# A change to a kernel

A Trainium2 kernel in raw Bass. Each change is traced through the code before it is run; then its result is given, and at the end why.

## The inputs

From the reference program:

~~~python
D_MODEL = 1024
BATCH = 1
SEQ = 512
DEPTH = 1
HEAD_DIM = 64
DSA_HEADS = 8
DIFF_HEADS = 4
DIFF_DIM = 64
IDX_HEADS = 8
IDX_DIM = 64
TOPK_MAX = 256
D_FF = 4 * D_MODEL
ROPE_THETA = 10000.0
EPS = 1e-6
Q_BLOCK = 128
NEG = -1e30
DSA_W = DSA_HEADS * HEAD_DIM
DIFF_W = DIFF_HEADS * 2 * DIFF_DIM
MIX_W = DSA_W + DIFF_W
IN_SIZES = (DSA_W, DSA_W, DSA_W,
            IDX_HEADS * IDX_DIM, IDX_DIM, IDX_HEADS,
            DIFF_W, DIFF_W, DIFF_W)
IN_COLS = int(sum(IN_SIZES))
SPLIT_POINTS = tuple(int(v) for v in np.cumsum(IN_SIZES)[:-1])
f32 = jnp.float32
N_HEADS_ATTN = 8
N_KV_HEADS = 2
HEAD_DIM_ATTN = 64
ATTN_GROUP = N_HEADS_ATTN // N_KV_HEADS
WINDOW = 128
ATTN_BLOCK = WINDOW
N_REL_BUCKETS = 32
REL_MAX_DISTANCE = 128
N_HEADS_MLSTM = 4
HEAD_DIM_MLSTM = 128
MLSTM_CHUNK = 64
CONV_WIDTH = 5
ATTN_Q_W = N_HEADS_ATTN * HEAD_DIM_ATTN
ATTN_KV_W = N_KV_HEADS * HEAD_DIM_ATTN
MLSTM_W = N_HEADS_MLSTM * HEAD_DIM_MLSTM
MLSTM_GATE_W = 2 * 2 * N_HEADS_MLSTM
def setup_inputs(seed=0):
    out = dict(first_inputs(seed))
    for name, value in second_inputs(seed + 1).items():
        if name != "x":
            out[name + "_2"] = value
    return out
def setup_inputs(seed=0):
    import zlib
    import numpy as np
    out = dict(_drawn_inputs(seed))
    spreads = {}
    factors = {'g_post_mix': 2.721,
     'g_pre_mlp': 2.857,
     'g_post_mlp': 2.903,
     'lambda_q1': 8.0,
     'norm1_g_2': 8.0,
     'attn_q_gain_2': 8.0,
     'attn_k_gain_2': 8.0,
     'attn_sink_2': 8.0,
     'rel_bias_table_2': 2.926,
     'mlstm_conv_b_2': 64.0,
     'mlstm_out_gain_2': 8.0,
     'merge_b_2': 8.0,
     'norm2_g_2': 4.714,
     'b_router_group_2': 5.27,
     'b_router_expert_2': 7.163}
    for name, (base, spread) in spreads.items():
        noise = np.random.default_rng([zlib.crc32(name.encode()), seed]).standard_normal(out[name].shape)
        drawn = base * np.exp(spread * noise) if base else spread * noise
        out[name] = __import__('jax').numpy.asarray(drawn.astype(out[name].dtype))
    for name, factor in factors.items():
        out[name] = (out[name] * factor).astype(out[name].dtype)
    return out
~~~

## The kernel

This version passes the check below. Parts that the changes do not touch are left out, as marked.

~~~python
import math
from contextlib import ExitStack
import numpy as np
import concourse.bass as bass
from concourse import mybir
F32 = mybir.dt.float32
I32 = mybir.dt.int32
ALU = mybir.AluOpType
ACT = mybir.ActivationFunctionType
AX = mybir.AxisListType
P = 128
D = 1024
SEQ = 512
NT = SEQ // P
KT = D // P
# ... lines 16 to 25 left out
CONV = 5
DM = 128
MROWS = 36
NE, NG, EPG = 32, 4, 8
BLK = 64
NBLK = -(-SEQ // BLK)
N_SMALL = 15
MAXJOBS = 2 * SEQ // BLK
ROUND = 1.5 * 2.0 ** 23
FIXED = 3
DOUBLE_AT = (6, 12, 18, 24)
DOUBLES = len(DOUBLE_AT)
STATIC = NE + DOUBLES
BLOCKS = STATIC + MAXJOBS + 2
# ... lines 40 to 52 left out
def build(nc, io, out):
    ctx = ExitStack()
    with ctx:
        def sb(name, shape, dt=F32):
            return ctx.enter_context(nc.sbuf_tensor(name, shape, dt))
        def sem(name):
            return ctx.enter_context(nc.semaphore(name))
        ps = ctx.enter_context(nc.psum_tensor("ps", [P, 8, 512], F32))
        W = sb("W", [P, 8 * 4096 + 8 * 516])
# ... lines 62 to 65 left out
        hT = W[:, 7 * 4096:8 * 4096].rearrange("p (k t) -> p k t", k=KT)
        mix = sb("mix", [P, NT, D])
        yT = sb("yT", [P, KT, SEQ])
        cbuf = W[:, 8 * 4096:]
        stage = sb("stage", [P, 2, D])
        smb = sb("smb", [P, 4, 512])
        ptb = sb("ptb", [P, 2, 512])
        gb = sb("gb", [P, D])
        ident = sb("ident", [P, P])
        cmask = sb("cmask", [P, 512])
# ... lines 76 to 82 stand in the diff
            a = cur[0]
            cur[0] += n
            assert cur[0] <= 640
            return small[:, a:a + n]
        ss, std, rstd = col(16), col(16), col(16)
# ... lines 88 to 151 left out
        WO_FINAL = (19, 20, 21, 22)
# ... lines 153 to 169 left out
        wmask = smb[0:8, 2, :]
        bline = smb[0:8, 3, :]
        colsb = gw[3].rearrange("p (q i r) -> p q i r", q=3, i=NT)
# ... lines 173 to 180 stand in the diff
        convb = sb("convb", [P, 8])
        gateb = sb("gateb", [P, 16])
        sink = sb("sink", [P, 8])
        gqk = sb("gqk", [P, 2])
        mergeb = sb("mergeb", [P, 16])
        btab = sb("btab", [NE, 8])
# ... lines 187 to 193 stand in the diff
        lg = cbuf[:, 0:NT * (NG + NE)].rearrange("p (i c) -> p i c", i=NT)
        msel = cbuf[:, 256:256 + 3 * NT * NE].rearrange("p (q i e) -> p q i e", q=3, i=NT)
        both_rows = cbuf[:, 256 + 2 * NT * NE:256 + 3 * NT * NE]
        sums = cbuf[:, 640:640 + 4 * NE].rearrange("p (q e) -> p q e", q=4)
        third_and_pair = cbuf[:, 576:896].rearrange("p (q z) -> p q z", q=2)[:, :, 0:NE]
        r_pick = cbuf[:, 768:1024].rearrange("p (c i e) -> p c i e", c=2, i=NT)
        wpos = sb("wpos", [P, 2, NT])
        tokid = sb("tokid", [P, 2, NT])
        iot = sb("iot", [P, P])
        idcol = sb("idcol", [BLK, 4], I32)
        tables = cmask[0:1, 0:MAXJOBS + NE].bitcast(I32)
        jobs, placed = tables[:, 0:MAXJOBS], tables[:, MAXJOBS:]
        njobs = sb("njobs", [1, 1], I32)
# ... lines 207 to 209 left out
        def work(*shape):
            n = int(np.prod(shape))
            a = rcur[0]
            rcur[0] += n
            assert rcur[0] <= 1024
            v = rtw[:, a:a + n]
            names = "abc"[:len(shape)]
            if len(shape) == 1:
                return v
            return v.rearrange(f"p ({' '.join(names)}) -> p {' '.join(names)}", **dict(zip(names, shape)))
# ... lines 220 to 223 left out
        r_sel = work(NT, EPG, NG)
        r_rank = work(NT, NE)
# ... lines 226 to 241 stand in the diff
        hidT = yTw[:, 1536:1792].rearrange("p (k t) -> p k t", k=4)
        slot_weight = yTw[64:128, 3200:3200 + BLOCKS]
        sgate, hid = yTw[64:128, 1920:2432], yTw[64:128, 2688:3200]
        row_ids = small[0:BLK, cur[0]:cur[0] + BLOCKS].bitcast(I32)
        id_work = small[0:BLK, cur[0] + BLOCKS:cur[0] + 2 * BLOCKS]
# ... lines 247 to 283 left out
        turn_src, turn_done, turn_evac = sem("turn_src"), sem("turn_done"), sem("turn_evac")
# ... lines 285 to 293 left out
        y_done, x_ready = sem("y_done"), sem("x_ready")
# ... lines 295 to 312 left out
        gate_prod, gate_kept, gate_read = sem("gate_prod"), sem("gate_kept"), sem("gate_read")
# ... lines 314 to 320 stand in the diff
        wu_load = [sem(f"wu_load{s}") for s in range(3)]
# ... lines 322 to 325 left out
        EXPERT = ("xt", "xT", "gu", "silu", "hid", "ht", "hT", "down", "ys")
        ex = {n: sem(f"ex_{n}") for n in EXPERT}
# ... lines 328 to 338 left out
        for chunk, dst in ((4, qaT), (5, kaT)):
# ... lines 340 to 351 left out
        C_GATES = b + 1
# ... lines 353 to 398 left out
        M1 = units[N_UNITS1]["m"]
# ... lines 400 to 410 left out
        for half in range(2):
# ... lines 412 to 447 left out
        T_PRE, T_MIX, T_MLP, T_N1, T_BR, T_N2 = range(6)
        NORM = {T_PRE: 0, T_MLP: 1, T_N1: 2, T_N2: 3}
        def turn_bank(n, i, half):
            if n in (T_MIX, T_MLP):
                return 2 + half
            if n == T_PRE:
                return (2 * i + half) % 7
            if n == T_BR:
                return i
            return (2 * i + half) % 4
        TURNS1 = [(T_MIX, 0), (T_MIX, 1), (T_MIX, 2), (T_MLP, 0), (T_MIX, 3), (T_MLP, 1), (T_MLP, 2), (T_MLP, 3)]
        def turned_by(n, i):
            if n in (T_MIX, T_MLP):
                return 8 + sum(len(turned_halves(a)) for a, _ in TURNS1[:TURNS1.index((n, i)) + 1])
            return {T_PRE: 0, T_N1: 20, T_BR: 28, T_N2: 32}[n] + len(turned_halves(n)) * (i + 1)
# ... lines 463 to 472 left out
        def _(sp):
            for i in range(NT):
                sp.dma_start(x[:, i, :], io["x"][0, i * P:(i + 1) * P, :]).then_inc(x_load[i], 16)
            def load(c, src):
# ... lines 477 to 479 left out
                dst = kv_view(c) if c == C_GATES else ring_view(c, k, n)
# ... lines 481 to 550 left out
            sp.wait_ge(turn_evac, turned_by(T_BR, NT - 1))
# ... lines 552 to 558 left out
            sp.dma_start(views[1][1 - first], source[1 - first][1]).then_inc(loads[1 - first][1], 16)
# ... lines 560 to 569 stand in the diff
            sp.dma_start(views[2][1], source[1][2]).then_inc(wu_load[2], 16)
            sp.wait_ge(idT_done, 2)
            sp.dma_start(views[2][2], source[2][2]).then_inc(wd_load[2], 16)
            sp.wait_ge(job_ready, 1)
            for q in range(FIXED, NE):
                at = next(b for r, b in ORDER if r == q) - FIXED
                which = sp.value_load(placed[0:1, at:at + 1], min_val=0, max_val=NE - 1)
                sp.wait_ge(ex["gu"], last_of(q - 3) + 1)
                for j in range(2):
                    sp.dma_start(views[q % 3][j], source[j][which]).then_inc(loads[j][q % 3], 16)
                sp.wait_ge(ex["down"], last_of(q - 3) + 1)
# ... lines 581 to 599 left out
        def _(pool):
            step = [0]
            def then(ins):
                step[0] += 1
                ins.then_inc(zero_ready, 1)
                pool.wait_ge(zero_ready, step[0])
# ... lines 606 to 637 left out
            def gate_w_sums(c):
# ... lines 639 to 650 left out
                pool.tensor_tensor(s1_, a11, a21, ALU.subtract).then_inc(w_sums, 1)
# ... lines 652 to 664 left out
            pool.wait_ge(hsum_done, 8)
# ... lines 666 to 672 stand in the diff
            pool.wait_ge(u_done, 1)
# ... lines 674 to 676 left out
            then(pool.memset(allone, 1.0))
# ... lines 678 to 683 stand in the diff
            out_sum("M1", wo_b(0, 0), wo_b(1, 1), ALU.add)
            out_sum("M6", wo_b(0, 0), wo_b(0, 1), ALU.add)
            pool.wait_ge(ids_ready, 1)
            for s in range(2):
                pool.wait_ge(h_store[s], 16 * (NT // 2))
            def gather_tokens(s):
                pool.sem_inc(fetches, 1)
                pool.indirect_dma_start(out=xs[0:BLK, s, :], out_offset=None, in_=h_dram,
                                        in_offset=bass.IndirectOffsetOnAxis(ap=idcol[:, s:s + 1], axis=0),
                                        bounds_check=SEQ - 1, oob_is_err=False).then_inc(gather[s], 16)
            nth = [0]
            def index_column(col_, b):
                nth[0] += 1
                pool.tensor_copy(idcol[:, col_:col_ + 1], row_ids[:, b:b + 1]).then_inc(idcol_ready, 1)
# ... lines 698 to 730 left out
            with pool.If(n > 0):
                with pool.Fori(0, n) as j:
                    pool.wait_ge(ex["xt"], j + (STATIC + 2))
                    pool.tensor_copy(idcol[:, 0:1], row_ids[:, bass.ds(j + (STATIC + 2), 1)]).then_inc(idcol_ready, 1)
                    pool.wait_ge(idcol_ready, j * 2 + (base + 1))
                    gather_tokens(0)
                    pool.wait_ge(ex["ys"], j + (STATIC + 1))
                    pool.tensor_copy(idcol[:, 2:3], row_ids[:, bass.ds(j + STATIC, 1)]).then_inc(idcol_ready, 1)
# ... lines 739 to 742 left out
        def _(pe):
            free_when = {}
            def take(*banks):
                for b in banks:
                    if b in free_when:
                        pe.wait_ge(*free_when.pop(b))
            pe.wait_ge(const_ready, 2)
# ... lines 750 to 757 stand in the diff
                    else:
                        pe.wait_ge(mnorm_done, i + 1)
                    for half in turned_halves(n):
                        b = turn_bank(n, i, half)
                        take(b)
                        for k in range(4):
                            f = (4 * half + k) * P
                            t = src[:, i, f:f + P] if src is not None else stage[:, i % 2, f:f + P]
# ... lines 766 to 772 stand in the diff
                    pe.wait_ge(ring_load[c % 2], 16 * (c // 2 + 1))
                    chunk_seen[0] = c
            def group(bank, wait, value):
                take(bank)
                free_when[bank] = (wait, value)
            pe.wait_ge(x_load[1], 32)
            pe.transpose(ps[:, 7, 0:KT], vec_rows[0:KT], ident[0:KT, 0:KT]).then_inc(vecs_done, 1)
# ... lines 780 to 782 left out
            pe.transpose(ps[:, 7, P:P + N_VECS], vec_rows, ident[0:N_VECS, 0:N_VECS]).then_inc(vecs_done, 1)
            free_when[7] = (vecs_taken, 2)
            turn(T_PRE, [2, 3])
            pe.wait_ge(turn_evac, 8)
# ... lines 787 to 892 left out
            for a in range(N_STEPS + 3):
# ... lines 894 to 901 left out
                if piece(a):
                    g, part = piece(a)
# ... lines 904 to 1263 left out
            for name in WO[:6]:
                wo_product(name)
# ... lines 1266 to 1293 stand in the diff
            pe.wait_ge(masks_ready, 1)
            pe.wait_ge(sel_ready, 1)
# ... lines 1296 to 1316 stand in the diff
                ins.then_inc(ex["xt"], 1)
            wviews = [[expert_w[s][j].rearrange("p (k n) -> p k n", k=k) for j, k in enumerate((8, 8, 4))] for s in range(3)]
            def gate_up(s, w, ks=range(KT)):
# ... lines 1320 to 1323 left out
                if KT - 1 in ks:
                    ins.then_inc(ex["gu"], 1)
                return ins
            def turn_hidden():
# ... lines 1328 to 1330 left out
                ins.then_inc(ex["ht"], 1)
            def down(s):
# ... lines 1333 to 1336 left out
                ins.then_inc(ex["down"], 1)
            def turn_rows(n):
                pe.wait_ge(ex["hid"], n + 1)
                turn_hidden()
            def block_down(n):
                q, _ = ORDER[n]
                pe.wait_ge(ex["hT"], n + 1)
                pe.wait_ge(wd_load[q % 3], 16 * (q // 3 + 1))
                if n:
                    pe.wait_ge(ex["ys"], n)
# ... lines 1347 to 1353 stand in the diff
                pe.wait_ge(wg_load[q % 3], 16 * (q // 3 + 1))
                pe.wait_ge(wu_load[q % 3], 16 * (q // 3 + 1))
                if n == LAST_IN_0:
                    gate_up(s, q % 3, range(4)).then_inc(ov["half_free"], 1)
# ... lines 1358 to 1363 stand in the diff
                    block_down(n - 1)
                turn_rows(n)
            block_down(STATIC - 1)
            pe.wait_ge(job_ready, 1)
            n = pe.value_load(njobs[0:1, 0:1], min_val=0, max_val=MAXJOBS)
            with pe.If(n > 0):
                with pe.Fori(0, n) as j:
                    pe.wait_ge(ex["xT"], j + (STATIC + 1))
# ... lines 1372 to 1378 left out
                    pe.wait_ge(ex["hT"], j + (STATIC + 1))
# ... lines 1380 to 1383 left out
        def _(act):
            steps = [0]
            def then(ins):
                steps[0] += 1
                ins.then_inc(ac, 1)
                act.wait_ge(ac, steps[0])
# ... lines 1390 to 1392 left out
            def norm(n, i):
                q = 4 * NORM[n] + i
                if n == T_PRE:
                    act.wait_ge(x_load[i], 32 if i == 1 else 16)
                else:
                    act.wait_ge(x_ready, WO_FINAL[i] if n == T_N2 else {T_MLP: 0, T_N1: 4}[n] + i + 1)
                sumsq(scratch if n == T_MLP else ptb[:, :, :], x[:, i, :].rearrange("p (a b) -> p a b", a=2), ss[:, q:q + 1], sumsq_done, q + 1)
                act.activation(std[:, q:q + 1], ss[:, q:q + 1], ACT.Sqrt, bias=epsc[:, 0:1], scale=1.0 / D
                               ).then_inc(std_done, 1)
# ... lines 1402 to 1417 left out
            for name, pattern in VECS[1:]:
                src = io[name][0].rearrange(pattern, p=P)
# ... lines 1420 to 1434 left out
            def dense1(g):
                kind, _, _, dst = G1[g]
# ... lines 1437 to 1539 left out
            def dense(n):
# ... lines 1541 to 1544 left out
                src = ps[:, bank, :]
# ... lines 1546 to 1676 left out
            for c in (2, 3):
# ... lines 1678 to 1680 left out
                gate_sigmoids(c, False)
# ... lines 1682 to 1688 stand in the diff
            def take_half(i, half):
                act.wait_ge(turn_done, turned_by(T_N2, i) - 1 + half)
                act.activation(hT[:, 4 * half:4 * half + 4, i * P:(i + 1) * P],
                               ps[:, turn_bank(T_N2, i, half), :].rearrange("p (k t) -> p k t", k=4), ACT.Copy
# ... lines 1693 to 1726 stand in the diff
            def rows(n, s):
                act.wait_ge(ex["down"], n)
                act.activation(ys[0:64, s, 0:512], ps[0:64, 4, :], ACT.Copy)
                act.activation(ys[0:64, s, 512:1024], ps[64:128, 4, :], ACT.Copy).then_inc(ex["ys"], 1)
# ... lines 1731 to 1736 stand in the diff
                    rows(n, (n - 1) % 2)
            act.wait_ge(job_ready, 1)
# ... lines 1739 to 1745 left out
        def _(dve):
            steps = [0]
            def then(ins):
                steps[0] += 1
                ins.then_inc(dv, 1)
                dve.wait_ge(dv, steps[0])
            def bc(col_, n):
                return col_.unsqueeze(len(col_.shape)).broadcast_to(list(col_.shape) + [n])
            turned = [0]
            def take_turned(n, i, halves=None, taken=1):
                for half in halves or turned_halves(n):
                    g = turned[0]
                    turned[0] += 1
                    dve.wait_ge(turn_done, g + 1)
                    src = ps[:, turn_bank(n, i, half), :].rearrange("p (k t) -> p k t", k=4)
                    dst = (yT if n == T_BR else hT)[:, 4 * half:4 * half + 4, i * P:(i + 1) * P]
                    if n == T_BR:
                        then(dve.tensor_tensor(dst, src, bc(gcol[:, 4, 4:8], P), ALU.mult))
                        dve.tensor_tensor(dst, dst, sigT[:, :, i * P:(i + 1) * P], ALU.mult).then_inc(turn_evac, 1)
                    else:
                        gi = {T_PRE: 0, T_MIX: 1, T_MLP: 2, T_N1: 3}[n]
                        dve.tensor_tensor(dst, src, bc(gcol[:, gi, 4 * half:4 * half + 4], P), ALU.mult
                                          ).then_inc(turn_evac, taken)
            def norm_stage(n, i):
                q = 4 * NORM[n] + i
# ... lines 1771 to 1779 stand in the diff
                                             in1=gb[:, :].rearrange("p (q k) -> p q k", k=KT),
# ... lines 1781 to 1784 left out
            def norm(n):
                for a in range(NT + 1):
                    if a < NT:
                        norm_stage(n, a)
                    if a >= 1:
                        take_turned(n, a - 1)
            def add_normed(e, n, i):
# ... lines 1792 to 1801 left out
                dve.tensor_tensor(x[:, i, :], x[:, i, :], st, ALU.add).then_inc(x_ready, 1)
            dve.wait_ge(const_ready, 2)
            dve.wait_ge(vecs_done, 1)
            dve.tensor_copy(gcol[:, 0, :], ps[:, 7, 0:8]).then_inc(vecs_taken, 1)
# ... lines 1806 to 1813 left out
            for i in (2, 3):
                take_turned(T_PRE, i, range(1), 2)
# ... lines 1816 to 1822 stand in the diff
            dve.wait_ge(vecs_taken, 2)
# ... lines 1824 to 1828 left out
            dve.sem_inc(lam_dot, 1)
# ... lines 1830 to 1843 left out
            def dense1(g):
                kind, _, _, dst = G1[g]
# ... lines 1846 to 2046 left out
            s1, acc, both, spare = (smb[:, n, :] for n in range(4))
# ... lines 2048 to 2263 left out
            def head_sum(r):
# ... lines 2265 to 2273 left out
                for b_ in range(2):
                    dst = mix[:, 2 * b_:2 * b_ + 2, at]
# ... lines 2276 to 2363 left out
            def wo_post(name, t):
                n = WO.index(name)
                dve.wait_ge(y_done, 16 + 2 * n + t + 1)
                if n:
                    dve.wait_ge(x_ready, 8 + 2 * (n - 1) + t + 1)
                for pair, half, op in goes_to[name]:
                    at = x[:, 2 * pair + t, half * 512:(half + 1) * 512]
                    ins = dve.tensor_tensor(at, at, ps[:, wo_bank[name] + t, :], op)
                ins.then_inc(x_ready, 1)
            for name in WO[:5]:
                for t in range(2):
# ... lines 2375 to 2386 stand in the diff
            dve.tensor_scalar(block_start, iot[:, 0:BLOCKS], float(BLK), None, ALU.mult)
            then(dve.tensor_scalar(r_place, iot[:, 0:8], -64.0, None, ALU.add))
# ... lines 2389 to 2395 stand in the diff
                then(dve.tensor_reduce(out_max, vals, AX.X, ALU.max))
                then(dve.tensor_tensor(eq, vals, bc(out_max, n), ALU.is_equal))
# ... lines 2398 to 2402 left out
            dve.tensor_tensor(r_gd, gl, bc(r_gm, NG), ALU.subtract).then_inc(r_exp, 1)
# ... lines 2404 to 2408 left out
            dve.wait_ge(route_act, 5)
            dve.tensor_tensor(r_dv, r_v2, r_v1, ALU.subtract).then_inc(r_exp, 1)
# ... lines 2411 to 2415 left out
            both = msel[:, 2, :, :]
            dve.tensor_tensor(both, msel[:, 0, :, :], msel[:, 1, :, :], ALU.add).then_inc(sel_ready, 1)
# ... lines 2418 to 2421 left out
            dve.wait_ge(route_act, 6)
# ... lines 2423 to 2426 left out
            then(dve.tensor_tensor(wpos[:, 0, :], r_low, r_gm, ALU.mult))
# ... lines 2428 to 2433 stand in the diff
            then(dve.tensor_reduce(r_ov, more, AX.X, ALU.add))
            rest = slice(FIXED, NE)
            then(dve.tensor_scalar(r_one, r_ov[:, rest], 1.0, None, ALU.is_equal))
            then(dve.tensor_tensor_scan(r_ord, allone[:, rest], r_one, 0.0, ALU.mult, ALU.add))
# ... lines 2438 to 2454 stand in the diff
                                          in1=ranks, op0=ALU.mult, op1=ALU.add))
            then(dve.scalar_tensor_tensor(out=over, in0=ranks, scalar=float(BLK),
# ... lines 2457 to 2464 left out
            for c in range(2):
                four = slice(NT * c, NT * (c + 1))
# ... lines 2467 to 2504 stand in the diff
                    ins = dve.tensor_copy(xsT[:, s, 4 * half:4 * half + 4, :],
                                          ps[:, half, 0:4 * 96].rearrange("p (k t) -> p k t", k=4)[:, :, 0:BLK])
                ins.then_inc(ex["xT"], 1)
# ... lines 2508 to 2524 stand in the diff
                with dve.Fori(0, n) as j:
# ... lines 2526 to 2548 left out
def kernel(**inputs):
# ... lines 2550 to 2552 left out
    arrays, io = {}, {}
    given = {name: np.ascontiguousarray(inputs[name]) for name in _INS}
    for name, a in {**given, **shape_constants()}.items():
        arrays[f"in_{name}"] = a
        io[name] = nc.dram_tensor(f"in_{name}", a.shape, mybir.dt.from_np(a.dtype), kind="ExternalInput").ap()
# ... lines 2558 to 2561 left out
~~~

## The check

Each version is built for the chip and then run in the instruction-level simulator with its race detector on. The run must end, and the outputs must be finite and agree with the reference within bounds. A version can fail by a data race, a semaphore race, a deadlock, NaN or inf, wrong values, a read of memory that it has not written, or a refusal by the build. The simulator fills memory that was never written with NaN and refuses most reads of bytes that still belong to an earlier tile. The race detector takes semaphore waits and drains, with what follows from them, as order. Queue order serves between TensorE's matmuls and transposes, except in the row-tile case below; on another engine it does not order a compute instruction's write after an earlier compute instruction's read, whatever the distance. It also counts as data races, when nothing orders them, two engines on one PSUM bank and 32-partition quadrant, reads included; two matmuls from different row tiles of one tiling mode into one bank and quadrant; and two Pool instructions in which different Q7 cores both read or both write the same 16 partitions, the cores being counted from each operand's start partition. A wait on an engine's compute instruction covers its earlier compute instructions. Most reads of SBUF or PSUM bytes last written under another tensor's name are refused, padding included.

## Change 1, to the kernel above

~~~diff
--- before.py
+++ after.py
@@ -76,7 +76,7 @@
         fmask = sb("fmask", [P, P])
         rope = yT[:, 0:2, :]
         ones = sb("ones", [P, P])
-        gcol = sb("gcol", [P, 6, 8])
+        gcol = sb("gcol", [P, 7, 8])
         small = sb("small", [P, 640])
         cur = [0]
         def col(n):
@@ -173,8 +173,8 @@
         COL_ROWS = (0, 1, 3)
         VECS = (("g_pre_mix", "(k p) -> k p"), ("g_pre_mlp", "(k p) -> k p"), ("norm1_g_2", "(k p) -> k p"),
                 ("mlstm_out_gain_2", "h p -> h p"), ("g_diff_sub", "(k p) -> k p"), ("mlstm_conv_b_2", "(k p) -> k p"),
-                ("merge_b_2", "(k p) -> k p"), ("mlstm_conv_w_2", "w (k p) -> (w k) p"))
-        N_VECS = 3 * KT + 4 + 1 + 8 + 16 + 8 * CONV
+                ("merge_b_2", "(k p) -> k p"), ("mlstm_conv_w_2", "w (k p) -> (w k) p"), ("norm2_g_2", "(k p) -> k p"))
+        N_VECS = 3 * KT + 4 + 1 + 8 + 16 + 8 * CONV + KT
         vec_rows = mix[0:N_VECS, 1, 0:P]
         mden = sb("mden", [P, 4, 4])
         convw = sb("convw", [P, 8, CONV])
@@ -187,7 +187,7 @@
         yTw = yT[:, :, :].rearrange("p a b -> p (a b)")
         late = 3456
         wr = smb[:, 0, 0:KT * (NG + NE)].rearrange("p (k e) -> p k e", k=KT)
-        lgT = smb[0:NG + NE, 1, :]
+        lgT = smb[0:64 + NG + NE, 1, :]
         ltri = yTw[:, late:late + P]
         allone = yTw[:, late + P:late + 2 * P]
         br = sb("br", [P, NG + NE])
@@ -226,16 +226,14 @@
         r_ov, r_cum, block_start = work(NE), work(NE), work(BLOCKS)
         r_two, r_jobs, r_near, r_far = (work(NE) for _ in range(4))
         r_one, r_ord, r_neg, r_move = (work(NE - FIXED) for _ in range(4))
+        r_first, r_at, r_col = work(2 * NT), work(2, NE), work(2)
         more = cbuf[:, 1088:1088 + NE * (NBLK - 1)].rearrange("p (e k) -> p e k", e=NE)
-        j_ex = smb[0:1, 3, 0:MAXJOBS]
         r_rows = work(2, NT)
         r_blk, r_slot = work(2 * NT), work(2 * NT)
         place_hot = cbuf[:, 1312:1312 + 2 * NT * BLK].rearrange("p (n r) -> p n r", n=2 * NT)
-        block_tok = cbuf[:, 1280 + 2 * NT * P:1280 + 2 * NT * (P + BLOCKS)].rearrange("p (n b) -> p n b", n=2 * NT)
-        block_weight = cbuf[:, 1280 + 2 * NT * (P + BLOCKS):1280 + 2 * NT * (P + 2 * BLOCKS)].rearrange("p (n b) -> p n b", n=2 * NT)
-        j_le = smb[0:1, 2, 0:MAXJOBS * NE].rearrange("p (j e) -> p j e", e=NE)
-        q_ex = smb[0:1, 3, 64:64 + NE - FIXED]
-        q_is = yTw[0:1, 1800:1800 + (NE - FIXED) ** 2].rearrange("p (q e) -> p q e", e=NE - FIXED)
+        tok_weight = cbuf[:, 2304:2304 + 4 * NT * BLOCKS].rearrange("p (n b) -> p n b", n=2 * NT)
+        block_tok, block_weight = tok_weight[:, :, 0:BLOCKS], tok_weight[:, :, BLOCKS:]
+        first_hot = cbuf[:, 3200:3200 + 2 * NT * BLK].rearrange("p (n r) -> p n r", n=2 * NT)
         xs = mix[:, 0:2, :]
         ys = mix[:, 2:4, :]
         xsT = yTw[:, 0:16 * BLK].rearrange("p (s k t) -> p s k t", s=2, k=KT)
@@ -314,7 +312,9 @@
         logits_done, r_exp, route_act = sem("logits_done"), sem("r_exp"), sem("route_act")
         h_store = [sem(f"h_store{s}") for s in range(2)]
         sel_ready, rank_done, slots_ready = sem("sel_ready"), sem("rank_done"), sem("slots_ready")
-        wr_load, masks_ready = sem("wr_load"), sem("masks_ready")
+        wr_load, wr_scaled, masks_ready = sem("wr_load"), sem("wr_scaled"), sem("masks_ready")
+        last_taken, first_ready = sem("last_taken"), sem("first_ready")
+        table_cols, table_rows, weights_ready = sem("table_cols"), sem("table_rows"), sem("weights_ready")
         fetches = sem("fetches")
         idT_done, ids_ready, job_ready = sem("idT_done"), sem("ids_ready"), sem("job_ready")
         wg_load = [sem(f"wg_load{s}") for s in range(3)]
@@ -560,10 +560,11 @@
             sp.dma_start(views[1][first], source[first][1]).then_inc(loads[first][1], 16)
             sp.wait_ge(y_done, 18 + 2 * WO.index("M7"))
             sp.dma_start(views[1][2], source[2][1]).then_inc(loads[2][1], 16)
-            sp.wait_ge(x_ready, WO_FINAL[-1])
             for i in range(NT):
+                sp.wait_ge(x_ready, WO_FINAL[i])
                 sp.dma_start(out[0, i * P:(i + 1) * P, :], x[:, i, :]).then_inc(out_store, 16)
             sp.wait_ge(turn_src, 4 * NORM[T_N2] + NT)
+            sp.wait_ge(turn_done, turned_by(T_N2, NT - 1))
             sp.wait_ge(out_store, 16 * NT)
             sp.dma_start(views[2][0], source[0][2]).then_inc(wg_load[2], 16)
             sp.wait_ge(logits_done, 5)
@@ -666,7 +667,7 @@
             pool.wait_ge(gate_prod, 20)
             pool.dma_start(gb[:, :], io["norm2_g_2"].partition_broadcast(P).rearrange("p o d -> p (o d)")).then_inc(gb_load, 16)
             for dst, name in ((wr[:, :, 0:NG], "w_router_group_2"), (wr[:, :, NG:NG + NE], "w_router_expert_2")):
-                pool.dma_start(dst, io[name][0].rearrange("(p k) e -> p k e", p=P), allow_slow_non_contiguous=True
+                pool.dma_start(dst, io[name][0].rearrange("(k p) e -> p k e", p=P), allow_slow_non_contiguous=True
                                ).then_inc(wr_load, 16)
             def out_sum(name, a, b, op):
                 pool.tensor_tensor(wo_bsum[name], a, b, op).then_inc(w_sums, 1)
@@ -678,6 +679,8 @@
             then(pool.memset(ltri, 0.0))
             pool.affine_select(out=ltri, in_=ltri, compare_op=ALU.is_ge, fill=1.0,
                                base=0, pattern=[[-1, P]], channel_multiplier=1).then_inc(masks_ready, 1)
+            pool.wait_ge(wr_load, 32)
+            pool.tensor_tensor(wr, wr, gcol[:, 6, :].unsqueeze(2).broadcast_to([P, KT, NG + NE]), ALU.mult).then_inc(wr_scaled, 1)
             pool.wait_ge(ring_load[(C_WO2 + 1) % 2], 16 * ((C_WO2 + 1) // 2 + 1))
             out_sum("M3", wo_b(0, 1), wo_b(1, 1), ALU.subtract)
             out_sum("M7", wo_b(1, 0), wo_b(1, 1), ALU.add)
@@ -750,8 +753,10 @@
             turns = [0]
             def turn(n, tiles=range(NT)):
                 for i in tiles:
-                    src = (mix if n in (T_MIX, T_BR) else None)
-                    if n in NORM:
+                    src = mix if n in (T_MIX, T_BR) else x if n == T_N2 else None
+                    if n == T_N2:
+                        pe.wait_ge(x_ready, WO_FINAL[i])
+                    elif n in NORM:
                         pe.wait_ge(turn_src, 4 * NORM[n] + i + 1)
                     elif n == T_MIX:
                         pe.wait_ge(o_evac, i + 1)
@@ -766,7 +771,7 @@
                             ins = pe.transpose(ps[:, b, k * P:(k + 1) * P], t, ident[:, :])
                         ins.then_inc(turn_done, 1)
                         turns[0] += 1
-                        free_when[b] = (turn_evac, turns[0])
+                        free_when[b] = (last_taken, half + 1) if (n, i) == (T_N2, NT - 1) else (turn_evac, turns[0])
             chunk_seen = [-1]
             def use_chunk(c):
                 if c != chunk_seen[0]:
@@ -1266,28 +1271,37 @@
             wo_product("M6", [0])
             turn(T_N2, [0])
             wo_product("M6", [1])
-            turn(T_N2, [1])
-            pe.wait_ge(wr_load, 32)
-            take(5)
+            turn(T_N2, [1, 2, 3])
+            pe.wait_ge(wr_scaled, 1)
+            nall = NG + NE
             def logits(i):
-                pe.wait_ge(turn_evac, turned_by(T_N2, i))
-                for k in range(KT):
-                    ins = pe.matmul(ps[0:NG + NE, 5 + 2 * (i % 2), 0:P], wr[:, k, :], hT[:, k, i * P:(i + 1) * P],
-                                    start=(k == 0), stop=(k == KT - 1))
+                bank = 5 + 2 * (i % 2)
+                if i < 2:
+                    take(bank)
+                else:
+                    pe.wait_ge(route_act, i - 1)
+                if i < NT - 1:
+                    pe.wait_ge(turn_evac, turned_by(T_N2, i))
+                else:
+                    pe.wait_ge(last_taken, 2)
+                for k in range(4):
+                    for part in range(2):
+                        ins = pe.matmul(ps[64 * part:64 * part + nall, bank, 0:P], wr[:, 4 * part + k, :],
+                                        hT[:, 4 * part + k, i * P:(i + 1) * P], start=(k == 0), stop=(k == 3))
                 ins.then_inc(logits_done, 1)
             def logits_back(i):
                 pe.wait_ge(route_act, i + 1)
-                return pe.transpose(ps[:, 4, i * (NG + NE):(i + 1) * (NG + NE)], lgT[:, i * P:(i + 1) * P],
-                                    ident[0:NG + NE, 0:NG + NE])
+                for part in range(2):
+                    rows_ = slice(64 * part, 64 * part + nall)
+                    ins = pe.matmul(ps[:, 4, i * nall:(i + 1) * nall], lgT[rows_, i * P:(i + 1) * P], ident[rows_, rows_],
+                                    start=(part == 0), stop=(part == 1))
+                return ins
             logits(0)
-            turn(T_N2, [2])
-            take(7)
             logits(1)
-            turn(T_N2, [3])
             take(4, 6)
             logits_back(0)
+            logits(2)
             logits_back(1)
-            logits(2)
             logits(3)
             logits_back(2)
             logits_back(3).then_inc(logits_done, 1)
@@ -1296,21 +1310,27 @@
             pe.matmul(ps[:, 5, 0:NT * NE], ltri, both_rows[:, 0:NT * NE], start=True, stop=False)
             pe.matmul(ps[:, 5, NE:2 * NE], allone, both_rows[:, 0:NE], start=False, stop=False)
             pe.wait_ge(sel_ready, 2)
-            pe.matmul(ps[:, 5, 2 * NE:4 * NE], allone, sums[:, 0:2, :], start=False, stop=True)
+            pe.matmul(ps[:, 5, 2 * NE:4 * NE], allone, sums[:, 0:2, :], start=False, stop=True).then_inc(rank_done, 1)
             pe.matmul(ps[:, 7, 0:NE], allone, sums[:, 2, :], start=True, stop=True).then_inc(rank_done, 1)
-            for c in range(2):
-                pe.wait_ge(slots_ready, c + 1)
-                for n in range(NT * c, NT * (c + 1)):
-                    ins = pe.matmul(ps[0:BLK, 6, 0:BLOCKS], place_hot[:, n, :], block_tok[:, n, :],
-                                    start=(n == 0), stop=(n == 2 * NT - 1))
+            take(3)
+            pe.wait_ge(first_ready, 1)
+            for e in range(2):
+                for i in range(NT):
+                    ins = pe.matmul(ps[0:BLK, 3, 2 * e:2 * e + 2], first_hot[:, 2 * i + e, :], tokid[:, :, i],
+                                    start=(i == 0), stop=(i == NT - 1))
             ins.then_inc(idT_done, 1)
-            pe.wait_ge(slots_ready, 3)
-            for n in range(2 * NT):
-                ins = pe.matmul(ps[64:128, 7, 0:BLOCKS], place_hot[:, n, :], block_weight[:, n, :],
-                                start=(n == 0), stop=(n == 2 * NT - 1))
-            ins.then_inc(idT_done, 1)
-            pe.wait_ge(ids_ready, 2)
-            take(0, 1, 2, 3)
+            pe.wait_ge(table_cols, 1)
+            for n in range(2):
+                ins = pe.transpose(ps[:, 3, P * (n + 1):P * (n + 2)], r_col[:, n:n + 1].broadcast_to([P, P]), ident[:, :])
+            ins.then_inc(table_rows, 1)
+            take(0, 1, 2)
+            def all_slots():
+                for c in range(2):
+                    pe.wait_ge(slots_ready, c + 1)
+                    for n in range(NT * c, NT * (c + 1)):
+                        ins = pe.matmul(ps[0:BLK, 6, 0:2 * BLOCKS], place_hot[:, n, :], tok_weight[:, n, :],
+                                        start=(n == 0), stop=(n == 2 * NT - 1))
+                ins.then_inc(idT_done, 1)
             def turn_tokens(s):
                 for k in range(KT):
                     ins = pe.transpose(ps[:, k // 4, (k % 4) * 96:(k % 4 + 1) * 96], xs[0:96, s, k * P:(k + 1) * P], ident[0:96, 0:96])
@@ -1347,7 +1367,6 @@
                 down(q % 3)
             pe.wait_ge(gather[0], 16)
             turn_tokens(0)
-            pe.wait_ge(route_act, 7)
             for n, (q, _) in enumerate(ORDER):
                 s = n % 2
                 pe.wait_ge(ex["xT"], n + 1)
@@ -1358,6 +1377,8 @@
                     gate_up(s, q % 3, range(4, KT))
                 else:
                     gate_up(s, q % 3)
+                if n == 0:
+                    all_slots()
                 pe.wait_ge(gather[1 - s], 16 * ((n + 1) // 2 + 1))
                 turn_tokens(1 - s)
                 if n:
@@ -1682,7 +1703,7 @@
                 gate_sigmoids(c, True)
             def logits_copy(t):
                 act.wait_ge(logits_done, t + 1)
-                act.activation(lgT[:, t * P:(t + 1) * P], ps[0:NG + NE, 5 + 2 * (t % 2), 0:P], ACT.Copy).then_inc(route_act, 1)
+                act.activation(lgT[:, t * P:(t + 1) * P], ps[0:64 + NG + NE, 5 + 2 * (t % 2), 0:P], ACT.Copy).then_inc(route_act, 1)
             def keep_row(i):
                 act.wait_ge(turn_src, 4 * NORM[T_N2] + i + 1)
                 act.dma_start(h_dram[i * P:(i + 1) * P, :], stage[:, i % 2, :]).then_inc(h_store[i % 2], 16)
@@ -1693,34 +1714,35 @@
                                ).then_inc(turn_evac, 1)
             then(act.activation(std[:, 4 * NORM[T_N2]:4 * NORM[T_N2] + 1], epsc[:, 0:1], ACT.Sqrt))
             norm(T_N2, 0)
+            norm(T_N2, 1)
             keep_row(0)
-            norm(T_N2, 1)
+            norm(T_N2, 2)
             take_half(0, 0)
             take_half(0, 1)
-            norm(T_N2, 2)
             keep_row(1)
-            norm(T_N2, 3)
             take_half(1, 0)
             take_half(1, 1)
-            keep_row(2)
-            logits_copy(0)
+            norm(T_N2, 3)
             take_half(2, 0)
             take_half(2, 1)
-            logits_copy(1)
+            logits_copy(0)
+            keep_row(2)
+            for t in range(1, NT):
+                logits_copy(t)
             keep_row(3)
-            take_half(3, 0)
-            take_half(3, 1)
-            for t in range(2, NT):
-                logits_copy(t)
             for n in range(2):
                 act.wait_ge(r_exp, n + 1)
                 if n == 0:
                     act.activation(r_ge, r_gd, ACT.Exp).then_inc(route_act, 1)
                 else:
                     act.activation(r_x2, r_dv, ACT.Exp).then_inc(route_act, 1)
-            act.wait_ge(ex["xt"], 1)
-            act.activation(xsT[:, 0, 4:8, :], ps[:, 1, 0:4 * 96].rearrange("p (k t) -> p k t", k=4)[:, :, 0:BLK], ACT.Copy
-                           ).then_inc(route_act, 1)
+            def first_tokens(n):
+                act.wait_ge(ex["xt"], n + 1)
+                for half in range(2):
+                    ins = act.activation(xsT[:, n, 4 * half:4 * half + 4, :],
+                                         ps[:, half, 0:4 * 96].rearrange("p (k t) -> p k t", k=4)[:, :, 0:BLK], ACT.Copy)
+                ins.then_inc(ex["xT"], 1)
+            first_tokens(0)
             def hidden_silu(n):
                 act.wait_ge(ex["gu"], n)
                 act.activation(sgate, ps[0:64, 2, :], ACT.Silu).then_inc(ex["silu"], 1)
@@ -1731,6 +1753,10 @@
             for n in range(STATIC + 1):
                 if n < STATIC:
                     hidden_silu(n + 1)
+                if n == 0:
+                    act.wait_ge(idT_done, 2)
+                    act.activation(slot_weight, ps[0:BLK, 6, BLOCKS:2 * BLOCKS], ACT.Copy).then_inc(weights_ready, 1)
+                    first_tokens(1)
                 if n:
                     if n > 2:
                         act.wait_ge(rows_out, 16 * (n - 2))
@@ -1771,9 +1797,10 @@
                 dve.wait_ge(std_done, q + 1)
                 then(dve.reciprocal(rstd[:, q:q + 1], std[:, q:q + 1]))
                 if i >= 2:
-                    dve.wait_ge(turn_done, turned_by(n, i - 2))
                     if n == T_N2:
                         dve.wait_ge(h_store[i % 2], 16 * (i // 2))
+                    else:
+                        dve.wait_ge(turn_done, turned_by(n, i - 2))
                 if n == T_N2:
                     dve.scalar_tensor_tensor(out=stage[:, i % 2, :].rearrange("p (k q) -> p q k", k=KT),
                                              in0=x[:, i, :].rearrange("p (q k) -> p q k", k=KT), scalar=rstd[:, q:q + 1],
@@ -1816,7 +1843,8 @@
                 turned[0] += 1
             dve.wait_ge(vecs_done, 2)
             for dst, at, n in ((gcol[:, 2, :], 8, 8), (gcol[:, 3, :], 16, 8), (gcol[:, 4, 4:8], 24, 4),
-                               (gcol[:, 5, 0:1], 28, 1), (convb[:, :], 29, 8), (mergeb[:, :], 37, 16)):
+                               (gcol[:, 5, 0:1], 28, 1), (convb[:, :], 29, 8), (mergeb[:, :], 37, 16),
+                               (gcol[:, 6, :], 53 + 8 * CONV, KT)):
                 dve.tensor_copy(dst, ps[:, 7, P + at:P + at + n])
             dve.tensor_copy(convw[:, :, :], ps[:, 7, P + 53:P + 53 + 8 * CONV].rearrange("p (w k) -> p k w", w=CONV)
                             ).then_inc(vecs_taken, 1)
@@ -2375,12 +2403,16 @@
                     wo_post(name, t)
             dve.wait_ge(gb_load, 48)
             wo_post("M1", 0)
+            wo_post("M1", 1)
             norm_stage(T_N2, 0)
-            wo_post("M1", 1)
             wo_post("M6", 0)
             norm_stage(T_N2, 1)
             wo_post("M6", 1)
             norm_stage(T_N2, 2)
+            for half in range(2):
+                dve.wait_ge(turn_done, turned_by(T_N2, NT - 1) - 1 + half)
+                dve.tensor_copy(hT[:, 4 * half:4 * half + 4, (NT - 1) * P:],
+                                ps[:, turn_bank(T_N2, NT - 1, half), :].rearrange("p (k t) -> p k t", k=4)).then_inc(last_taken, 1)
             norm_stage(T_N2, 3)
             dve.memset(r_two[:, 0:FIXED], 0.0)
             dve.tensor_copy(r_near[:, 0:FIXED], iot[:, 0:FIXED])
@@ -2389,7 +2421,8 @@
             dve.wait_ge(logits_done, 5)
             nall = NG + NE
             then(dve.tensor_tensor(lg[:, :, :], ps[:, 4, 0:NT * nall].rearrange("p (i c) -> p i c", i=NT),
-                                   br[:, :].unsqueeze(1).broadcast_to([P, NT, nall]), ALU.add))
+                                   bc(rstd[:, 4 * NORM[T_N2]:4 * NORM[T_N2] + NT], nall), ALU.mult))
+            then(dve.tensor_tensor(lg[:, :, :], lg[:, :, :], br[:, :].unsqueeze(1).broadcast_to([P, NT, nall]), ALU.add))
             gl = lg[:, :, 0:NG]
             el = lg[:, :, NG:nall].rearrange("p i (g e) -> p i e g", g=NG)
             def first_best(vals, n, out_max, eq, low, out_hot):
@@ -2428,6 +2461,15 @@
             then(dve.tensor_tensor(wpos[:, 1, :], wpos[:, 0, :], r_x2, ALU.mult))
             dve.wait_ge(masks_ready, 1)
             dve.wait_ge(rank_done, 1)
+            ranks = ps[:, 5, 0:NT * NE].rearrange("p (i e) -> p i e", i=NT)
+            then(dve.scalar_tensor_tensor(out=r_first.rearrange("p (i e) -> p i e", i=NT), in0=ranks[:, :, 0:2], scalar=1.0,
+                                          in1=both[:, :, 0:2], op0=ALU.add, op1=ALU.mult))
+            dve.tensor_tensor(first_hot, bc(r_first, BLK), iot[:, 1:BLK + 1].unsqueeze(1).broadcast_to([P, 2 * NT, BLK]),
+                              ALU.is_equal).then_inc(first_ready, 1)
+            dve.wait_ge(rank_done, 2)
+            def token_ids(dst, src, work_):
+                then(dve.tensor_scalar(work_, src, float(-SEQ), float(-SEQ), ALU.is_ge, ALU.mult))
+                return dve.scalar_tensor_tensor(out=dst, in0=src, scalar=float(2 * SEQ), in1=work_, op0=ALU.add, op1=ALU.add)
             cnt = ps[:, 7, 0:NE]
             then(dve.tensor_tensor(more, bc(cnt, NBLK - 1), block_start[:, 1:NBLK].unsqueeze(1).broadcast_to([P, NE, NBLK - 1]),
                                    ALU.is_gt))
@@ -2438,17 +2480,23 @@
             then(dve.scalar_tensor_tensor(out=r_two[:, rest], in0=r_ord, scalar=float(DOUBLES), in1=r_one, op0=ALU.is_le, op1=ALU.mult))
             then(dve.tensor_tensor(r_jobs, r_ov, r_two, ALU.subtract))
             dve.tensor_tensor_scan(r_cum, allone[:, 0:NE], r_jobs, 0.0, ALU.mult, ALU.add)
+            dve.wait_ge(idT_done, 1)
+            token_ids(idcol[:, 0:2], ps[0:BLK, 3, 0:4].rearrange("p (e c) -> p e c", c=2)[:, :, 0], id_work[:, 0:2]).then_inc(ids_ready, 1)
             then(dve.scalar_tensor_tensor(out=r_neg, in0=r_ord, scalar=r_ord[:, NE - FIXED - 1:NE - FIXED], in1=iot[:, 0:NE - FIXED],
                                           op0=ALU.subtract, op1=ALU.subtract))
             then(dve.scalar_tensor_tensor(out=r_move, in0=r_ord, scalar=-1.0, in1=r_neg, op0=ALU.add, op1=ALU.add))
             then(dve.tensor_tensor(r_move, r_move, r_one, ALU.mult))
-            dve.scalar_tensor_tensor(out=r_near[:, rest], in0=r_move, scalar=float(FIXED), in1=r_neg, op0=ALU.add, op1=ALU.subtract)
+            then(dve.scalar_tensor_tensor(out=r_near[:, rest], in0=r_move, scalar=float(FIXED), in1=r_neg, op0=ALU.add, op1=ALU.subtract))
+            row_no = tokid[:, 0, 0:1]
+            dve.tensor_scalar(r_at[:, 1], r_cum, row_no, float(2 * SEQ), ALU.subtract, ALU.is_le)
+            then(dve.tensor_scalar(r_at[:, 0], r_near, row_no, float(2 * SEQ), ALU.subtract, ALU.is_equal))
+            then(dve.tensor_tensor(r_at[:, 0], r_at[:, 0], iot[:, 0:NE], ALU.mult))
+            dve.tensor_reduce(r_col, r_at, AX.X, ALU.add).then_inc(table_cols, 1)
             then(dve.scalar_tensor_tensor(out=r_far, in0=r_cum, scalar=float(DOUBLES), in1=r_jobs, op0=ALU.add, op1=ALU.subtract))
             then(dve.scalar_tensor_tensor(out=r_ord, in0=r_ord, scalar=-1.0, in1=r_far[:, rest], op0=ALU.add, op1=ALU.subtract))
             then(dve.tensor_tensor(r_ord, r_ord, r_two[:, rest], ALU.mult))
             then(dve.tensor_tensor(r_far[:, rest], r_far[:, rest], r_ord, ALU.add))
             then(dve.scalar_tensor_tensor(out=r_far, in0=r_far, scalar=float(NE - 1), in1=r_near, op0=ALU.add, op1=ALU.subtract))
-            ranks = ps[:, 5, 0:NT * NE].rearrange("p (i e) -> p i e", i=NT)
             over = both
             dve.tensor_scalar(r_far, r_far, float(BLK), None, ALU.mult)
             then(dve.scalar_tensor_tensor(out=r_rank, in0=r_near.unsqueeze(1).broadcast_to([P, NT, NE]), scalar=float(BLK),
@@ -2467,38 +2515,17 @@
                 at = block_tok[:, four, :]
                 then(dve.tensor_tensor(at, bc(r_blk[:, four], BLOCKS), iot[:, 0:BLOCKS].unsqueeze(1).broadcast_to([P, NT, BLOCKS]),
                                        ALU.is_equal))
+                then(dve.tensor_tensor(block_weight[:, four, :], at, bc(wpos[:, c, :], BLOCKS), ALU.mult))
                 dve.tensor_tensor(at, at, bc(tokid[:, c, :], BLOCKS), ALU.mult)
                 dve.tensor_tensor(place_hot[:, four, :], bc(r_slot[:, four], BLK),
                                   iot[:, 0:BLK].unsqueeze(1).broadcast_to([P, NT, BLK]), ALU.is_equal).then_inc(slots_ready, 1)
-            for c in range(2):
-                four = slice(NT * c, NT * (c + 1))
-                at = block_weight[:, four, :]
-                then(dve.tensor_tensor(at, bc(r_blk[:, four], BLOCKS), iot[:, 0:BLOCKS].unsqueeze(1).broadcast_to([P, NT, BLOCKS]),
-                                       ALU.is_equal))
-                ins = dve.tensor_tensor(at, at, bc(wpos[:, c, :], BLOCKS), ALU.mult)
-            ins.then_inc(slots_ready, 1)
-            dve.wait_ge(idT_done, 1)
-            def token_ids(dst, a, n):
-                then(dve.tensor_scalar(id_work[:, a:a + n], ps[0:BLK, 6, a:a + n], float(-SEQ), float(-SEQ), ALU.is_ge, ALU.mult))
-                return dve.scalar_tensor_tensor(out=dst, in0=ps[0:BLK, 6, a:a + n], scalar=float(2 * SEQ), in1=id_work[:, a:a + n],
-                                                op0=ALU.add, op1=ALU.add)
-            token_ids(idcol[:, 0:2], 0, 2).then_inc(ids_ready, 1)
-            token_ids(row_ids[:, 2:BLOCKS], 2, BLOCKS - 2)
-            dve.tensor_copy(row_ids[:, 0:2], idcol[:, 0:2]).then_inc(ids_ready, 1)
+            then(dve.tensor_copy(njobs[:, :], r_cum[0:1, NE - 1:NE]))
+            dve.wait_ge(table_rows, 1)
+            dve.tensor_copy(placed[:, 0:NE - FIXED], ps[0:1, 3, P + FIXED:P + NE])
+            then(dve.tensor_scalar(jobs, ps[0:1, 3, 2 * P:2 * P + MAXJOBS], float(NE - 1), None, ALU.min))
+            dve.sem_inc(job_ready, 1)
             dve.wait_ge(idT_done, 2)
-            then(dve.tensor_copy(slot_weight, ps[64:128, 7, 0:BLOCKS]))
-            then(dve.tensor_copy(njobs[:, :], r_cum[0:1, NE - 1:NE]))
-            then(dve.tensor_tensor(j_le, r_cum[0:1, :].unsqueeze(1).broadcast_to([1, MAXJOBS, NE]),
-                                   bc(iot[0:1, 0:MAXJOBS], NE), ALU.is_le))
-            then(dve.tensor_reduce(j_ex, j_le, AX.X, ALU.add))
-            then(dve.tensor_scalar(j_ex, j_ex, float(NE - 1), None, ALU.min))
-            then(dve.tensor_copy(jobs, j_ex))
-            others = [1, NE - FIXED, NE - FIXED]
-            then(dve.tensor_tensor(q_is, r_near[0:1, rest].unsqueeze(1).broadcast_to(others), bc(iot[0:1, rest], NE - FIXED), ALU.is_equal))
-            then(dve.tensor_tensor(q_is, q_is, iot[0:1, rest].unsqueeze(1).broadcast_to(others), ALU.mult))
-            then(dve.tensor_reduce(q_ex, q_is, AX.X, ALU.add))
-            then(dve.tensor_copy(placed[:, 0:NE - FIXED], q_ex))
-            dve.sem_inc(job_ready, 1)
+            token_ids(row_ids, ps[0:BLK, 6, 0:BLOCKS], id_work).then_inc(ids_ready, 1)
             def turned_tokens(s, n):
                 dve.wait_ge(ex["xt"], n)
                 for half in range(2):
@@ -2508,17 +2535,18 @@
             def hidden(e, b):
                 dve.wait_ge(ex["silu"], e + 1)
                 dve.wait_ge(ex["gu"], e + 1)
+                if b == slice(0, 1):
+                    dve.wait_ge(weights_ready, 1)
                 dve.scalar_tensor_tensor(out=hid.rearrange("r (k p) -> r p k", k=4), in0=sgate.rearrange("r (p k) -> r p k", k=4),
                                          scalar=slot_weight[:, b], in1=ps[64:128, 2, :].rearrange("r (p k) -> r p k", k=4),
                                          op0=ALU.mult, op1=ALU.mult).then_inc(ex["hid"], 1)
             def turned_hidden(n):
                 dve.wait_ge(ex["ht"], n)
                 dve.tensor_copy(hidT, ps[:, 6, 0:256].rearrange("p (k t) -> p k t", k=4)).then_inc(ex["hT"], 1)
-            dve.wait_ge(ex["xt"], 1)
-            dve.tensor_copy(xsT[:, 0, 0:4, :], ps[:, 0, 0:4 * 96].rearrange("p (k t) -> p k t", k=4)[:, :, 0:BLK]).then_inc(ex["xT"], 1)
             for n, (_, b) in enumerate(ORDER):
                 hidden(n, slice(b, b + 1))
-                turned_tokens(1 - n % 2, n + 2)
+                if n:
+                    turned_tokens(1 - n % 2, n + 2)
                 turned_hidden(n + 1)
             n = dve.value_load(njobs[0:1, 0:1], min_val=0, max_val=MAXJOBS)
             with dve.If(n > 0):
~~~

### Trace

1. Hunks in order.
- `gcol` 6→7 rows; `lgT` grows to partitions 0:100 of `smb[:,1,:]`; `VECS` gains `norm2_g_2`, `N_VECS` 93→101.
- New `r_first, r_at, r_col`; `tok_weight` (cbuf 2304:), `first_hot` (cbuf 3200:); `j_ex, j_le, q_ex, q_is` removed; six new semaphores.
- SP: per-tile `x_ready` waits, new `turn_done` wait.
- Pool: `wr` loaded as "(k p)", scaled by `gcol[:,6]`, `wr_scaled`.
- PE: T_N2 transposes read `x`; `logits` split into two column halves in banks 5/7; `logits_back` becomes two accumulating matmuls into bank 4; `rank_done` twice; bank 3 used for first ids and tables; `all_slots` into bank 6.
- ACT: copy of 100 partitions; reordered norm; `first_tokens`; `slot_weight` copy from bank 6.
- DVE: tile 3 evacuation (`last_taken`), rstd scaling of `lg`, `r_first`, tables, `token_ids` on banks 3 and 6, `weights_ready`.

2. Sizes. MAXJOBS=16, STATIC=36, BLOCKS=54, nall=36. cbuf has 8·516=4128 columns. `place_hot` is 1312..1824, `tok_weight` 2304..2304+16·54=3168, `first_hot` 3200..3712: disjoint and inside. `N_VECS`=24+4+1+8+16+40+8=101 ≤128; the new vector sits at 53+40=93, matching `53 + 8 * CONV`. The `work` total needs lines 220-223, left out; growth is 8+64+2=74 and cannot be summed.

3. `logits(i)`. Part 0 writes `ps[0:36, bank, 0:128]`, part 1 `ps[64:100, bank, 0:128]`. Both have K=128 from partition 0, so they share a row tile and differ in column tile. Part 0 touches quadrants 0-1, part 1 quadrants 2-3, so each `start=(k == 0)` clears only its own quadrants. The Trainium skill, "PSUM — Partial Sum Buffer", states groups in different quadrants of a bank are independent. The accumulation is sound. `wr` index 4·part+k matches `hT[:, 4*part+k]`, and with transposes of plain `x` columns f=k·128+p, the "(k p)" layout and `gcol[:,6,k]` agree.

4. `logits_copy` reads `ps[0:100, 5 or 7, 0:128]`. Who writes partitions 36..63? Not `logits`. They hold whatever earlier matmuls left in banks 5 and 7; T_PRE turns write banks (2i+half)%7 = 0..6,0 over all 128 partitions, so bank 5 is written by i=2, half=1. Bank 7 columns 0:8 and 128:229 come from the vec transposes; columns 8:128 depend on products in lines left out. `lgT[36:64]` is never read afterwards (`rows_` is 0:36 or 64:100), so stale finite values are harmless; an unwritten read here is unlikely but cannot be excluded from the printed lines.

5. `logits_back(0)`, by hand. part 0: `matmul(ps[:, 4, 0:36], lgT[0:36, 0:128], ident[0:36, 0:36], start=True)`. part 1: `matmul(ps[:, 4, 0:36], lgT[64:100, 0:128], ident[64:100, 64:100], start=False)`. Both contract over K=36. The first has operands starting at partition 0, the second at partition 64. The Trainium skill, "TensorE: Matmul & The Clock Gate", states the row tile position is taken from where lhsT and rhs start in SBUF. So these are row tiles (0,·) and (64,·), with identical shapes K=36, M=128, hence one tiling mode. Both write bank 4, partitions 0..127, all four quadrants, the same 36 columns.

6. Is anything between them? The loop body is only `rows_ = ...` and `ins = pe.matmul(...)`. The one wait, `pe.wait_ge(route_act, i + 1)`, stands before part 0 and concerns ACT's copy. Part 0 carries no increment, and no wait on it precedes part 1. Queue order serves between TensorE instructions except across row tiles, and the check counts two matmuls from different row tiles of one tiling mode into one bank and quadrant as a race. The PSUM page agrees: different row tiles must not access one bank at once without software synchronisation. The old line was a single transpose from partition 0, so this pair is new. This is a data race on every schedule, first at i=0, again at i=1, 2, 3.

7. Can anything fail before it? ACT order: norm 0, norm 1, keep_row(0), norm 2, take_half(0,·). `norm(T_N2,2)` waits `x_ready` 21 from `wo_post("M6",0)`, which needs `y_done` from `wo_product("M6",[0])`, issued before `turn(T_N2,[0])`. `turn(T_N2,[0])` waits `x_ready` 19 = `wo_post("M1",0)`. Banks: tile 0 uses 0,1; tile 1 2,3; tile 2 0,1, freed by `turn_evac` from take_half(0); tile 3 2,3, freed by take_half(1), which ACT issues before norm 3. DVE: `norm_stage(2)` waits `h_store[0]` 16, from keep_row(0), issued after `turn_src` 13 from `norm_stage(0)`. Tile 3 transposes need `x_ready` 22 = `wo_post("M6",1)`, before the DVE evacuation. No cycle appears. Bank takes inside `wo_product` are left out.

8. `turn_evac` counts: T_N2 now gives 33..38 from ACT only; tile 3 uses `last_taken`, and `logits(3)` and `free_when` wait on that. No printed wait for 39 or 40 remains. `logits(2)` waits `route_act` 1 (copy 0 freed bank 5), `logits(3)` waits 2 (bank 7); closed. ACT take_half(2) reads banks 0,1 while DVE reads 2,3: different banks.

9. Pool scale: `wr` waits `wr_load` 32; `gcol[:,6]` is written before `vecs_taken` 2, far earlier, and Pool's `gate_prod`/`u_done` waits lie behind later work. Both operands start at partition 0 in SBUF, legal. `out_store` reads of `x[i]` follow `x_ready` WO_FINAL[i]; the `views[2][0]` load over `x` now waits `turn_done` 40, covering the PE reads.

10. Later places. Bank 3: DVE `token_ids` reads `ps[0:64,3,0:4]` after `idT_done` 1; the table transposes wait `table_cols`, incremented by a later DVE instruction, so ordered. Bank 6: after `idT_done` 2, ACT reads `ps[0:64, 6, 54:108]` and DVE reads `ps[0:64, 6, 0:54]`. Both wait only on `idT_done` 2; DVE's `weights_ready` wait comes later, in `hidden`. That is two engines on bank 6, quadrants 0-1, reads included: a second race. `all_slots` has no `take(6)`; bank 6 was taken in `take(4, 6)`. `rank_done` 1 lets DVE read bank 5 while PE writes bank 7, different banks.

11. Weighing. The `logits_back` pair (steps 5-6) is certain on every schedule and is met first; the bank 6 ACT/DVE pair (step 10) follows and is the same class. A stale read in step 4 or a build refusal would come earlier but no printed line shows either. The forecast is a data race on PSUM bank 4.

Verdict before the run: it fails with a data race (chance of passing: 5 in 100).

### Result

The version failed with a data race.

~~~text
PsumBankConflict: PSUM bank conflict (core 0): PE WRITE(ps) and the earlier PE WRITE(ps) both use PSUM bank 4, partitions 0-31, and nothing orders them: the earlier instruction is PE instruction #2533 and engine PE is only synchronized with PE instructions through #2524. PSUM collision: two Tensor Engine matmuls from different row tiles (stationary operands at SBUF partitions 0 and 64, tiling mode 64x128) write the same PSUM bank quadrant (partitions 0-127 and 0-127) without ordering. The PE array runs different row tiles of one tiling mode concurrently; on trn2 this is NRT error 1004 (PSUM_COLLISION) at 4 or more fp32 columns per matmul and silently wrong sums at 1-2 columns.
Prior Instruction I-4993 :  PE Matmult wait:S[route_act]>=1 out=[dt.float32@ps_set+2048:[[4096, 128], [1, 36]]] in=[dt.float32@ident_set:[[128, 36], [1, 36]], dt.float32@smb_set+512:[[2048, 36], [1, 128]]] start_tensor_calc=True stop_tensor_calc=False tile_size=(64, 128) tile_position=(0, 0) 
Current Instruction I-4994 :  PE Matmult out=[dt.float32@ps_set+2048:[[4096, 128], [1, 36]]] in=[dt.float32@ident_set+8256:[[128, 36], [1, 36]], dt.float32@smb_set+131584:[[2048, 36], [1, 128]]] start_tensor_calc=False stop_tensor_calc=True tile_size=(64, 128) tile_position=(64, 0) 
~~~

## Trying a fix

Steps 5 and 6 found this fault: I-4993 and I-4994 are the two parts of `logits_back(0)`, with stationary operands at partitions 0 and 64, both writing bank 4. Every consecutive pair needs a completion wait. Step 10's ACT and DVE reads of bank 6 need one too.

~~~diff
--- before.py
+++ after.py
@@ -315,4 +315,5 @@
         wr_load, wr_scaled, masks_ready = sem("wr_load"), sem("wr_scaled"), sem("masks_ready")
         last_taken, first_ready = sem("last_taken"), sem("first_ready")
+        back_done = sem("back_done")
         table_cols, table_rows, weights_ready = sem("table_cols"), sem("table_rows"), sem("weights_ready")
         fetches = sem("fetches")
@@ -1294,6 +1295,11 @@
                 for part in range(2):
                     rows_ = slice(64 * part, 64 * part + nall)
+                    nth_back = 2 * i + part
+                    if nth_back:
+                        pe.wait_ge(back_done, nth_back)
                     ins = pe.matmul(ps[:, 4, i * nall:(i + 1) * nall], lgT[rows_, i * P:(i + 1) * P], ident[rows_, rows_],
                                     start=(part == 0), stop=(part == 1))
+                    if nth_back < 2 * NT - 1:
+                        ins.then_inc(back_done, 1)
                 return ins
             logits(0)
@@ -2526,4 +2532,5 @@
             dve.sem_inc(job_ready, 1)
             dve.wait_ge(idT_done, 2)
+            dve.wait_ge(weights_ready, 1)
             token_ids(row_ids, ps[0:BLK, 6, 0:BLOCKS], id_work).then_inc(ids_ready, 1)
             def turned_tokens(s, n):
~~~

Seven increments of `back_done` answer waits for 1 to 7, so all eight matmuls into bank 4 run in turn; the last keeps only `logits_done`. The DVE wait follows ACT's copy of bank 6, which needs only `ex["gu"]` 1 and `idT_done` 2, both from PE by then, so no cycle arises. Risks are one more semaphore, stale rows 36 to 63 of bank 7, and faults that the first race hid in the reworked tables. A pass is more likely than not. Chance of passing: 77 in 100.

The patched version passed the check.

The pass confirms that the patch cures the pair in `logits_back`; the patched version was not run on a chip. The bank 6 wait was not tested alone, so that it was needed is not proven. "Every consecutive pair needs a completion wait" is not shown: `logits(2)` and `logits(3)`, in another tiling mode, stand between some pairs. Those waits may be more than needed. The `weights_ready` wait in `hidden` is now redundant.

## Why change 1 failed

The Trainium skill, "PSUM — Partial Sum Buffer", gives the rule: different row tiles must not use one bank at once unless software orders them. The kernel before the change had a single transpose from partition 0 per tile, so queue order sufficed.

The same page has ACT and VectorE reads of one bank and quadrant collide too. A chip would be harmed by the matmul pair: it raises error 1004 at 4 or more fp32 columns, and this pair writes 36.

The trace in hindsight. Steps 5 and 6 decided it, with the right pair, bank and trip.

Step 4's doubt is settled by the pass: the simulator fills unwritten memory with NaN and fails a read of it, and `logits_copy` ran on banks 5 and 7 with partitions 36 to 63 included. Step 2's open `work` total fits, since its assert held, and step 7's search for a cycle is borne out.

Step 9 rested on left-out lines: that `views[2][0]` lies over `x`, and what orders Pool's read of `gcol[:, 6, :]`. Step 7 left the bank takes of `wo_product` unseen. The patched version passed with all of these unchanged.

Step 10's second race, ACT and DVE both reading bank 6 after `idT_done` 2, was never reported, because the first run stopped earlier and the patched version already orders the two.

To carry over. When a contraction is split into matmuls whose operands start at different SBUF partitions (0 and 64 here), check whether they write the same PSUM bank and quadrant. Queue order does not separate row tiles of one tiling mode, so such a pair needs a cure, for example a semaphore wait or an explicit drain between the two, different banks, or one matmul spanning both ranges.
